# A change to a kernel

A Trainium2 kernel in raw Bass. Each change is traced through the code before it is run; then its result is given, and at the end why.

## The inputs

From the reference program:

~~~python
D_MODEL = 1024
BATCH = 1
SEQ = 512
DEPTH = 1
DEC_BATCH = 8
DEC_SEQ = 4
PAST_LEN = 4096
PAGE_SIZE = 128
ML_HEADS = 4
ML_DK = 128
ML_DV = 128
GLA_HEADS = 4
GLA_DK = 64
GLA_DV = 128
GLA_RANK = 16
GLA_TAU = 16.0
MIX_WIDTH = ML_HEADS * ML_DV + GLA_HEADS * GLA_DV
CHUNK = 64
N_MEM = 256
XA_HEADS = 4
XA_DH = D_MODEL // XA_HEADS
D_FF = 2816
EPS = 1e-6
IN_SIZES = (ML_HEADS * ML_DK, ML_HEADS * ML_DK, ML_HEADS * ML_DV, ML_HEADS, ML_HEADS, ML_HEADS * ML_DV,
            GLA_HEADS * GLA_DK, GLA_HEADS * GLA_DK, GLA_HEADS * GLA_DV, GLA_RANK, GLA_HEADS * GLA_DV)
D_IN = sum(IN_SIZES)
kernel_name = 'hymba_mlstm_gla_macaron_memxattn_step'
~~~

The reference program's inputs, by name, type and shape:

~~~text
x_prompt: float32 [1, 512, 1024]
x_sample: float32 [8, 4, 1024]
mem_prompt: float32 [1, 256, 1024]
cache_mem_k: float32 [1, 8, 256, 4, 256]
cache_mem_v: float32 [1, 8, 256, 4, 256]
state_mlstm_c: float32 [1, 8, 4, 128, 128]
state_mlstm_n: float32 [1, 8, 4, 128]
state_mlstm_m: float32 [1, 8, 4]
state_gla_s: float32 [1, 8, 4, 64, 128]
ffn1_norm_g: float32 [1, 1024]
ffn1_w_gate: float32 [1, 1024, 2816]
ffn1_w_up: float32 [1, 1024, 2816]
ffn1_w_down: float32 [1, 2816, 1024]
mix_norm_g: float32 [1, 1024]
w_in: float32 [1, 1024, 3608]
mlstm_b_i: float32 [1, 4]
mlstm_b_f: float32 [1, 4]
mlstm_out_g: float32 [1, 512]
gla_w_a2: float32 [1, 16, 256]
gla_b_a: float32 [1, 256]
gla_out_g: float32 [1, 512]
w_out: float32 [1, 1024, 1024]
xattn_norm_g: float32 [1, 1024]
mem_norm_g: float32 [1, 1024]
xattn_w_q: float32 [1, 1024, 1024]
xattn_w_k: float32 [1, 1024, 1024]
xattn_w_v: float32 [1, 1024, 1024]
xattn_w_o: float32 [1, 1024, 1024]
ffn2_norm_g: float32 [1, 1024]
ffn2_w_gate: float32 [1, 1024, 2816]
ffn2_w_up: float32 [1, 1024, 2816]
ffn2_w_down: float32 [1, 2816, 1024]
final_norm_g: float32 [1024]
~~~

## The kernel

This version passes the check below. Parts that the changes do not touch are left out, as marked.

~~~python
import concourse.bass as bass
from concourse import mybir
from contextlib import ExitStack
D = 1024
ND = D // 128
TP, B, TS = 512, 8, 4
NS = B * TS
T = TP + NS
HT = T // 2
FF = 2816
NF = FF // 128
H, DK, DV, GK = 4, 128, 128, 64
L = 128
NC = TP // L
MEM = 256
EPS = 1e-6
# ... lines 17 to 19 left out
Z_GA, Z_GATE, Z_GQ, Z_GK, Z_GV, Z_MQ, Z_MK, Z_MV, Z_MO, Z_GG, NZ = 0, 1, 2, 4, 6, 10, 14, 18, 22, 26, 30
COL_MQ, COL_MI, COL_MF, COL_MO, COL_GQ, COL_GA, COL_GG = 0, 1536, 1540, 1544, 2056, 3080, 3096
C_ID, C_ONE, C_LEVEL, C_CAUSAL = 0, 128, 256, 256 + (LEVELS + 1) * 64
C_RESTART = C_CAUSAL + 128
C_SCAUSAL = C_RESTART + T
C_OWN = C_SCAUSAL + NS
# ... lines 26 to 31 stand in the diff
def build(nc, a, o):
    ctx = ExitStack()
    with ctx:
        sems = {}
        def sem(name):
            if name not in sems:
                sems[name] = ctx.enter_context(nc.semaphore(name))
            return sems[name]
        base = (nc.sbuf_base + 63) // 64 * 64
        AT_X = base
        AT_XN = AT_X + ND * T * 4
# ... lines 43 to 46 left out
        def at(name, shape, offset, dt=F32):
            size = 4
            for n in shape[1:]:
                size *= n
            assert offset + size <= END, name
            return nc.alloc_sbuf_tensor_at(name, shape, dt, offset=offset), (offset + size + 31) // 32 * 32
        x, _ = at("x", [128, ND, T], AT_X)
        xn_hi, p = at("xn_hi", [128, ND, T], AT_XN, F32R)
        xn_lo, _ = at("xn_lo", [128, ND, T], p, F32R)
# ... lines 56 to 59 left out
        for n in range(4):
            t_, p = at(f"raw{n}", [128, UNIT], p)
            raw.append(t_)
        for n in range(2):
            t_, p = at(f"w_hi{n}", [128, UNIT], p, F32R)
            w_hi.append(t_)
            t_, p = at(f"w_lo{n}", [128, UNIT], p, F32R)
# ... lines 67 to 70 left out
        gains, p = at("gains", [128, N_GAIN], p)
        rinv, p = at("rinv", [128, T], p)
        acc, p = at("acc", [128, T], p)
        sq, sig, hf = [], [], []
        AT_SQ = p
        for n in range(2):
            t_, p = at(f"sq{n}", [128, T], p)
            sq.append(t_)
            t_, p = at(f"sig{n}", [128, T], p)
            sig.append(t_)
            t_, p = at(f"hf{n}", [128, T], p)
# ... lines 82 to 99 left out
        for n in range(2):
            t_, p = at(f"kv_out{n}", [128, 2, 512], p)
            kv_out.append(t_)
# ... lines 103 to 111 left out
        for n in range(2):
            t_, p = at(f"lv_q{n}", [128, 2, T], p)
            lv_q.append(t_)
            t_, p = at(f"lv_k{n}", [128, 2, T], p)
            lv_k.append(t_)
# ... lines 117 to 119 left out
        lv_tmp, p = at("lv_tmp", [128, NC, H, 64], p)
        assert p <= AT_SQ + 6 * T * 4
        p = AT_XN
        v_tok, p = at("v_tok", [128, H, DV], p)
        kw_tok, p = at("kw_tok", [128, H, DK], p)
        gk_tok, p = at("gk_tok", [128, 2, 128], p)
        gv_tok, p = at("gv_tok", [128, H, DV], p)
        ew, p = at("ew", [128, H, L], p)
        pw, p = at("pw", [128, H, L], p)
        q_in, p = at("q_in", [128, H, L], p)
        den, p = at("den", [128, H, L], p)
        ucol, p = at("ucol", [128, 2 * H], p)
        il, p = at("il", [128, H], p)
        ring = []
        for n in range(3):
            t_, p = at(f"ring{n}", [128, B, DV], p)
            ring.append(t_)
# ... lines 137 to 140 left out
        s_n2, p = at("s_n2", [128, B, H], p)
        assert p <= AT_XN + 28672, p - AT_XN
        c_st, p = at("c_st", [128, H, DV], AT_XN + 28672)
        n_st, p = at("n_st", [128, H, 128], p)
# ... lines 145 to 154 stand in the diff
        p = AT_H
        xq, p = at("xq", [128, ND, T], p)
        kv = []
        for n in range(KV_RING):
            t_, p = at(f"kv{n}", [128, 2, D], p)
            kv.append(t_)
        kT = []
        for n in range(2):
            t_, p = at(f"kT{n}", [128, ND, MEM], p)
            kT.append(t_)
        prob, probT = [], []
        for n in range(2):
            t_, p = at(f"prob{n}", [128, H, MEM], p)
            prob.append(t_)
            t_, p = at(f"probT{n}", [128, ND, 128], p)
            probT.append(t_)
# ... lines 171 to 178 left out
        ps = ctx.enter_context(nc.psum_tensor("ps", [128, 8, 512], F32))
        gg_sig = [sq[0], sig[0], sq[1], sig[1]]
# ... lines 181 to 187 left out
        ones = const[:, C_ONE:C_ONE + 128]
# ... lines 189 to 194 left out
        def pair(buf):
            q = 2 * (buf % 4)
            return ps[:, q:q + 2, 0:HT]
# ... lines 198 to 206 stand in the diff
        B_N2 = B_DN1 + ND
        U_IN, B_IN = U_DN1 + 3 * ND, B_N2 + 1
        U_OUT, B_OUT = U_IN + NZ, B_IN + NZ
# ... lines 210 to 226 left out
        DN_K = [(0, 8), (8, 15), (15, 22)]
# ... lines 228 to 231 left out
        def _(sp):
# ... lines 233 to 237 left out
            def load(slot, src, free):
# ... lines 239 to 241 left out
                dst = raw[slot][:, 0:kts * cols].rearrange("p (k c) -> p k c", k=kts)
                sp.dma_start(dst, src).then_inc(raw_ready[slot], 16)
# ... lines 244 to 254 left out
            def load_down(n, u0):
                with sp.Fori(0, 2) as i:
                    for k in range(12):
                        lo, hi = DN_K[k % 3]
# ... lines 259 to 282 left out
        def _(pool):
            steps = [0]
            def link(ins):
                steps[0] += 1
                ins.then_inc(sem("pool_chain"), 1)
                pool.wait_ge(sem("pool_chain"), steps[0])
# ... lines 289 to 296 left out
            for n in range(4):
                pool.wait_ge(sem("evac"), (1, 2, 4, 5)[n])
                dst = (mem_k_out, mem_v_out)[n // 2][:, :, 512 * (n % 2):512 * (n % 2) + 512]
                pool.dma_start(dst, kv_out[n % 2][:, :, :]).then_inc(sem(f"kv_stored{n % 2}"), 16)
# ... lines 301 to 311 left out
            def load_state(n):
                src = c_in[n] if n < H else s_in[n - H]
                pool.dma_start(ring[n % 3][:, :, :], src).then_inc(sem(f"state_in{n % 3}"), 16)
# ... lines 315 to 322 left out
            for c in range(NC + 1):
                pool.wait_ge(sem("w_exp"), c + 1)
                if c < NC:
                    pool.tensor_tensor(ew[:, :, :], ew[:, :, :], causal.unsqueeze(1).broadcast_to([128, H, L]),
                                       ALU.mult).then_inc(sem("w_masked"), 1)
# ... lines 328 to 331 left out
            pool.wait_ge(sem("chunk_done"), NC)
            pool.wait_ge(sem("gla_out"), NC)
# ... lines 334 to 344 left out
            for n in range(H + 2):
                pool.wait_ge(sem("upd_free"), (1, 2, 3, 4, 6, 8)[n])
                dst = c_out[n] if n < H else s_out[n - H]
                pool.dma_start(dst, ring[n % 3][:, :, :]).then_inc(sem(f"state_out{n % 3}"), 16)
# ... lines 349 to 356 left out
            pool.sem_inc(sem("mixer_stored"), 1)
            for n in range(18):
                if n == 0:
                    pool.wait_ge(sem("ym_lo"), 8)
# ... lines 361 to 367 left out
                if n < 2:
                    src = (mem_k_out, mem_v_out)[n]
                else:
                    src = (a["cache_mem_k"], a["cache_mem_v"])[n // 10][0, (n - 2) % 8]\
                        .rearrange("(mb p) h d -> p mb (h d)", p=128)
                pool.dma_start(kv[n % KV_RING][:, :, :], src).then_inc(sem(f"kv_in{n % KV_RING}"), 16)
# ... lines 374 to 380 left out
        def _(act):
# ... lines 382 to 384 left out
            def link(ins):
                steps[0] += 1
                ins.then_inc(sem("act_chain"), 1)
                act.wait_ge(sem("act_chain"), steps[0])
            def split(u0, i=0, per=0):
# ... lines 390 to 392 left out
                act.activation(w_hi[u0 % 2][:, :], raw[u0 % 4][:, :], ACT.Copy).then_inc(sem("hi_done"), 1)
            def square(r, src, ready, value, i=0, per=0):
                act.wait_ge(ready, value)
                if r >= 2:
# ... lines 397 to 402 stand in the diff
                act.activation(rinv[:, :], sig[0][:, :], ACT.Exp, scale=-0.5).then_inc(sem("norm_inv"), 1)
            def norm_hi(g, d):
                act.wait_ge(sem("xf_done"), 8 * g + d + 1)
                act.activation(xn_hi[:, d, :], hf[d % 2][:, :], ACT.Copy).then_inc(sem("xnh_done"), 1)
            def norm(g, buf):
                norm_inverse(g, buf)
                for d in range(ND):
                    norm_hi(g, d)
            act.dma_start(mem_gain[:, :], a["mem_norm_g"][0].rearrange("(n p) -> n p", p=128))\
               .then_inc(sem("mem_gain_in"), 16)
            rows_of = [("ffn1_norm_g", G_FFN1, 8), ("mix_norm_g", G_MIX, 8), ("xattn_norm_g", G_XA, 8),
                       ("ffn2_norm_g", G_FFN2, 8), ("final_norm_g", G_FIN, 8),
                       ("mem_norm_g", G_MEM, 8), ("mlstm_out_g", G_ML, 4), ("gla_out_g", G_GLA, 4), ("gla_b_a", G_BA, 2)]
            for name, g, n in rows_of:
                src = a[name] if name == "final_norm_g" else a[name][0]
                act.dma_start(gain_rows[g:g + n, :], src.rearrange("(n p) -> n p", p=128))\
                    .then_inc(sem("gains_in"), 16)
            act.wait_ge(sem("mem_in"), 16)
            for mb in range(2):
                link(act.activation(mem_sq[:, :], mem_nat[:, mb, :], ACT.Square, accum_out=mem_r[:, 0, mb:mb + 1]))
            act.activation(mem_r[:, 1, :], mem_r[:, 0, :], ACT.Sqrt, bias=EPS, scale=1.0 / D)\
               .then_inc(sem("mem_root"), 1)
            act.wait_ge(sem("mem_f_done"), ND)
            act.activation(mem_hi[:, :, :], mem_f[:, :, :], ACT.Copy).then_inc(sem("mem_hi_done"), 1)
            split(0)
            split(1)
            def kv_evac(n, buf, last_unit):
# ... lines 430 to 432 left out
                act.activation(kv_out[n % 2][:, 0, :], ps[:, 2 * (buf % 4), :], ACT.Copy, scale=mem_r[:, 0, 0:1])
                act.activation(kv_out[n % 2][:, 1, :], ps[:, 2 * (buf % 4) + 1, :], ACT.Copy,
                               scale=mem_r[:, 0, 1:2]).then_inc(evac, 1)
            act.wait_ge(sem("mem_r_done"), 1)
            for u in range(16):
                if u == 3:
# ... lines 439 to 457 stand in the diff
                        if k % 2 == 0:
                            act.wait_ge(pe_unit, i * 4 + (u0 + k + 1))
                            act.wait_ge(evac, i * 4 + (b0 + k - 2))
                            act.activation(halves(sig[j][:, :]), pair(b0 + k), ACT.Sigmoid)\
                               .then_inc(sem("sig_done"), 1)
                            split(u0 + k + 2, i, 4)
                        else:
                            split(u0 + k + 2, i, 4)
                            act.wait_ge(evac, i * 4 + (b0 + k + 1))
                            act.activation(h_hi[:, bass.ds(i * 2 + j, 1), :].rearrange("p a t -> p (a t)"),
                                           hf[j][:, :], ACT.Copy).then_inc(sem("hh_done"), 1)
            def ffn_down(u0, b0, r0, last):
                def body(i, splits):
                    for k in range(12):
                        if k % 3 == 2:
                            d = k // 3
                            square(r0 + d, x[:, bass.ds(i * 4 + d, 1), :].rearrange("p a t -> p (a t)"), evac,
# ... lines 475 to 477 left out
                if last:
                    body(0, 12)
                    for k in range(12):
                        if k % 3 == 2:
                            d = k // 3
                            square(r0 + 4 + d, x[:, 4 + d, :], evac, b0 + 4 + d + 1)
# ... lines 484 to 488 left out
            def residual(u0, b0, r0):
                with act.Fori(0, 2) as i:
                    for k in range(4):
                        square(r0 + k, x[:, bass.ds(i * 4 + k, 1), :].rearrange("p a t -> p (a t)"), evac,
                               i * 4 + (b0 + k + 1), i, 4)
                        split(u0 + k + 2, i, 4)
            act.wait_ge(sem("kv_stored0"), 32)
            act.wait_ge(sem("kv_stored1"), 32)
# ... lines 497 to 502 stand in the diff
                act.activation(lv_e[:, :, :], lv_e[:, :, :], ACT.Exp, scale=-1.0 / TAU).then_inc(sem("lv_exp"), 1)
            for k in range(NZ):
                split(U_IN + k + 2)
                if k == S_DECAY:
                    act.wait_ge(sem("y_decay"), 1)
                    link(act.activation(lv_e[:, :, :], decay[:, :, :], ACT.Abs))
                    link(act.activation(lv_e[:, :, :], lv_e[:, :, :], ACT.Exp, scale=-1.0))
                    act.activation(lv_e[:, :, :], lv_e[:, :, :], ACT.Ln, bias=1.0).then_inc(sem("log_decay"), 1)
                if k in S_DIFF:
                    level_exp(S_DIFF.index(k) + 1)
                if k == S_SUM:
                    act.wait_ge(sem("lv_qk"), LEVELS + 1)
                    act.activation(lv_e[:, :, :], decay[:, :, :], ACT.Exp, scale=1.0 / TAU).then_inc(sem("in_exp"), 1)
                if k == S_IN:
                    act.wait_ge(sem("in_diff"), 1)
                    act.activation(lv_e[:, :, :], lv_e[:, :, :], ACT.Exp, scale=1.0 / TAU).then_inc(sem("in_exp"), 1)
                if k == S_GATE:
                    act.wait_ge(sem("y_rows"), 1)
                    link(act.activation(rows[:, R_T, :], rows[:, R_W, :], ACT.Abs))
                    link(act.activation(rows[:, R_T, :], rows[:, R_T, :], ACT.Exp, scale=-1.0))
                    act.activation(rows[:, R_T, :], rows[:, R_T, :], ACT.Ln, bias=1.0).then_inc(sem("log_rows"), 1)
                if k == S_ROWS + 1:
                    act.wait_ge(sem("rows_made"), 1)
                    for dst, src, scale in ((R_WI, R_WI, 1.0), (R_EM, R_M, -1.0), (R_WL, R_WL, 1.0)):
                        act.activation(rows[:, dst, :], rows[:, src, :], ACT.Exp, scale=scale)\
                           .then_inc(sem("rows_exp"), 1)
            act.wait_ge(evac, B_IN + NZ)
            act.activation(z[:, Z_MO:Z_MO + 4, :], z[:, Z_MO:Z_MO + 4, :], ACT.Sigmoid)
# ... lines 531 to 536 stand in the diff
                act.wait_ge(sem("pe_a"), 9 * c + 7)
                act.activation(v_tok[0:n, :, :], ps[0:n, 5, :].rearrange("p (h v) -> p h v", h=H), ACT.Copy)\
                   .then_inc(sem("tok_done"), 1)
                act.wait_ge(sem("pe_a"), 9 * c + 8)
                act.activation(gk_tok[0:n, :, :], ps[0:n, 6, 0:256].rearrange("p (h v) -> p h v", h=2), ACT.Copy)\
                   .then_inc(sem("tok_done"), 1)
                act.wait_ge(sem("pe_a"), 9 * c + 9)
                act.activation(gv_tok[0:n, :, :], ps[0:n, 7, :].rearrange("p (h v) -> p h v", h=H), ACT.Copy)\
                   .then_inc(sem("tok_done"), 1)
# ... lines 546 to 587 stand in the diff
                for k in range(4):
                    split(U_XQ + k + 2, i, 4)
            def exp_rows(n_mx, heads, scores, dst):
                for h in range(heads):
                    ins = act.activation(dst(h), scores(h), ACT.Exp, bias=xmx[:, h:h + 1], scale=1.0 / 16,
# ... lines 593 to 595 left out
            act.activation(kT[0][:, 0:4, :], ps[:, 0:2, :].rearrange("p b (k m) -> p (b k) m", k=2), ACT.Copy)\
               .then_inc(sem("kT_act"), 1)
            for tb in range(NC):
# ... lines 599 to 605 left out
                act.activation(xn_hi[:, :, tb * 128:tb * 128 + 128],
                               ps[:, q:q + 2, :].rearrange("p b (k t) -> p (b k) t", k=4), ACT.Copy)\
                   .then_inc(sem("av_hi"), 1)
            for b in range(B):
# ... lines 610 to 612 left out
                act.activation(kT[(b + 1) % 2][:, 0:4, :], k_banks(2 * b), ACT.Copy).then_inc(sem("kT_act"), 1)
# ... lines 614 to 616 left out
            act.activation(xn_hi[:, :, TP:T], ps[:, 5, 0:ND * NS].rearrange("p (k t) -> p k t", k=ND), ACT.Copy)\
# ... lines 618 to 630 left out
        def _(dve):
            pe_unit, evac = sem("pe_unit"), sem("evac")
            steps = [0]
            def link(ins):
                steps[0] += 1
                ins.then_inc(sem("dve_chain"), 1)
                dve.wait_ge(sem("dve_chain"), steps[0])
            def split(u0, i=0, per=0):
                dve.wait_ge(sem("hi_done"), i * per + (u0 + 1))
                dve.tensor_tensor(w_lo[u0 % 2][:, :], raw[u0 % 4][:, :], w_hi[u0 % 2][:, :].bitcast(F32),
                                  ALU.subtract).then_inc(sem("lo_done"), 1)
            def add_square(r, i=0, per=0):
                dve.wait_ge(sem("sq_done"), i * per + (r + 1))
                if not (r == 0):
                    dve.wait_ge(sem("acc_done"), i * per + r)
                dve.tensor_tensor(acc[:, :], acc[:, :], sq[r % 2][:, :], ALU.add).then_inc(sem("acc_done"), 1)
            def norm_scale(g, gain, d):
                if d == 0:
                    dve.wait_ge(sem("norm_inv"), g + 1)
                if d == 2:
                    dve.memset(acc[:, :], 0.0)
                if d < ND:
                    if d >= 2:
                        dve.wait_ge(sem("xnl_done"), 8 * g + d - 1)
                    dve.scalar_tensor_tensor(out=hf[d % 2][:, :], in0=x[:, d, :],
                                             scalar=gains[:, gain + d:gain + d + 1], in1=rinv[:, :], op0=ALU.mult,
                                             op1=ALU.mult).then_inc(sem("xf_done"), 1)
                if d >= 1:
                    dve.wait_ge(sem("xnh_done"), 8 * g + d)
                    dve.tensor_tensor(xn_lo[:, d - 1, :], hf[(d - 1) % 2][:, :], xn_hi[:, d - 1, :].bitcast(F32),
                                      ALU.subtract).then_inc(sem("xnl_done"), 1)
            def norm(g, gain):
                for d in range(ND + 1):
                    norm_scale(g, gain, d)
            link(dve.memset(acc[:, :], 0.0))
            dve.wait_ge(sem("gain_mm"), 1)
            link(dve.tensor_copy(gains[:, G_MEM:G_MEM + 8], ps[:, 7, 0:8]))
            for d in range(ND):
                dve.wait_ge(sem("memT_mm"), 2 * (d // 2) + 2)
                dve.tensor_scalar(mem_f[:, d, :], ps[:, d // 2, MEM * (d % 2):MEM * (d % 2) + MEM],
                                  gains[:, G_MEM + d:G_MEM + d + 1], None, ALU.mult).then_inc(sem("mem_f_done"), 1)
# ... lines 672 to 674 left out
            dve.tensor_tensor(mem_lo[:, :, :], mem_f[:, :, :], mem_hi[:, :, :].bitcast(F32), ALU.subtract)\
# ... lines 676 to 678 left out
            for u in range(16):
                split(u + 2)
                if u < ND:
                    q = 4 + 2 * (u % 2)
                    dve.wait_ge(sem("xT_mm"), u + 1)
                    dve.tensor_copy(x[:, u, 0:TP], ps[:, q, :])
# ... lines 685 to 699 stand in the diff
                    for k in range(4):
                        j = k // 2
                        if k % 2 == 0:
                            dve.wait_ge(sem("sig_done"), i * 2 + (p0 + j + 1))
                            dve.tensor_tensor(halves(sig[j][:, :]), pair(b0 + k), halves(sig[j][:, :]), ALU.mult)\
                               .then_inc(evac, 1)
                            split(u0 + k + 2, i, 4)
                        else:
                            dve.wait_ge(pe_unit, i * 4 + (u0 + k + 1))
                            dve.wait_ge(evac, i * 4 + (b0 + k))
                            dve.tensor_tensor(halves(hf[j][:, :]), pair(b0 + k), halves(sig[j][:, :]), ALU.mult)\
# ... lines 711 to 714 left out
                            dve.tensor_tensor(h_lo[:, fb, :].rearrange("p a t -> p (a t)"), hf[j][:, :],
                                              h_hi[:, fb, :].bitcast(F32).rearrange("p a t -> p (a t)"),
                                              ALU.subtract).then_inc(sem("hl_done"), 1)
            def add_block(d, buf, scale):
                dve.scalar_tensor_tensor(out=halves(x[:, d, :].rearrange("p a t -> p (a t)")), in0=pair(buf),
                                         scalar=scale, in1=halves(x[:, d, :].rearrange("p a t -> p (a t)")),
                                         op0=ALU.mult, op1=ALU.add).then_inc(evac, 1)
# ... lines 722 to 764 left out
            def level_diff(n):
                half = 1 << (n - 1)
                if n >= 2:
                    dve.wait_ge(sem("lv_qk"), n - 1)
                if half <= 16:
                    dst = lv_e[:, :, :].rearrange("p f t -> p (f t)").rearrange("p (b t) -> p b t", t=2 * half)
                    src = decay[:, :, :].rearrange("p f t -> p (f t)").rearrange("p (b t) -> p b t", t=2 * half)
                    dve.tensor_tensor(dst, src, src[:, :, half - 1:half].broadcast_to(list(src.shape)),
                                      ALU.subtract).then_inc(sem("lv_diff"), 1)
                else:
                    dst = lv_e[:, :, 0:TP].rearrange("p f (b t) -> p f b t", t=2 * half)
                    src = decay[:, :, 0:TP].rearrange("p f (b t) -> p f b t", t=2 * half)
                    dve.tensor_tensor(dst, src, src[:, :, :, half - 1:half].broadcast_to(list(src.shape)),
                                      ALU.subtract).then_inc(sem("lv_diff"), 1)
# ... lines 779 to 788 left out
            def level_masked(m):
# ... lines 790 to 792 left out
                for r in range(2):
                    dst = (lv_acc if m == 0 else lv_tmp)[:, :, r::2, :]
                    src = ps[:, 4 + 2 * (m % 2) + r, :].rearrange("p (c k t) -> p c k t", c=NC, k=2)
# ... lines 796 to 822 left out
            def into_chunk():
# ... lines 824 to 828 left out
                for n in range(2):
                    src = decay[:, n, 0:TP].rearrange("p (c t) -> p c t", c=NC)
                    dve.tensor_tensor(lv_e[:, n, 0:TP].rearrange("p (c t) -> p c t", c=NC),
                                      src[:, :, L - 1:L].broadcast_to([128, NC, L]), src, ALU.subtract)
                    src = decay[:, n, TP:T].rearrange("p (b t) -> p b t", b=B)
# ... lines 834 to 869 left out
            for k in range(NZ):
                dve.wait_ge(pe_unit, U_IN + k + 1)
                dve.tensor_copy(halves(z[:, k, :]), pair(B_IN + k if k < Z_GV else k % 2)).then_inc(evac, 1)
# ... lines 873 to 903 left out
            def chunk_weights(c, n):
# ... lines 905 to 924 left out
                dve.scalar_tensor_tensor(out=pw[0:n, :, 0:n], in0=ps[0:n, 3, 0:H * n]
                                         .rearrange("p (h t) -> p h t", h=H), scalar=DK ** -0.5,
                                         in1=ew[0:n, :, 0:n], op0=ALU.mult, op1=ALU.mult).then_inc(sem("p_done"), 1)
            def chunk_heads(c, n):
# ... lines 929 to 938 left out
                dve.tensor_tensor(z[:, Z_MQ:Z_MQ + H, t0:t0 + n],
                                  ps[:, 0, 0:H * n].rearrange("p (h t) -> p h t", h=H), den[:, :, 0:n], ALU.mult)\
                   .then_inc(sem("heads_done"), 1)
            for c in range(NC):
# ... lines 943 to 953 left out
                else:
                    for h in range(H):
                        dve.scalar_tensor_tensor(out=c_st[:, h, :], in0=c_st[:, h, :], scalar=il[:, h:h + 1],
                                                 in1=ps[:, 4, h * DV:(h + 1) * DV], op0=ALU.mult, op1=ALU.add)
                        dve.scalar_tensor_tensor(out=n_st[:, h, :], in0=n_st[:, h, :], scalar=il[:, h:h + 1],
                                                 in1=ps[:, 5, h * 128:(h + 1) * 128], op0=ALU.mult, op1=ALU.add)
                        r = 64 * (h % 2)
                        ins = dve.scalar_tensor_tensor(out=s_st[r:r + 64, h, :], in0=s_st[r:r + 64, h, :],
                                                 scalar=e_last[r:r + 64, h // 2, c:c + 1],
                                                 in1=ps[r:r + 64, 6, h * DV:(h + 1) * DV], op0=ALU.mult, op1=ALU.add)
                ins.then_inc(sem("chunk_done"), 1)
                dve.wait_ge(sem("chunk_done"), c + 1)
# ... lines 966 to 968 left out
            link(dve.tensor_copy(s_n[:, :, :], ps[:, 6, 300:300 + NS].rearrange("p (b h) -> p b h", b=B)))
            dve.tensor_tensor(s_qn[:, :, :].rearrange("p h (b t) -> p h b t", b=B),
                              q_in[:, :, 0:NS].rearrange("p h (b t) -> p h b t", b=B),
                              s_n[:, :, :].rearrange("p b h -> p h b").unsqueeze(3).broadcast_to([128, H, B, TS]),
                              ALU.mult).then_inc(sem("qn_done"), 1)
# ... lines 974 to 977 left out
            def own_values(u):
                if u >= 2:
                    dve.wait_ge(sem("upd_mm"), u - 1)
                src = (v_tok if u < H else gv_tok)[0:NS, u % H, :]
                dve.tensor_tensor(v_own[u % 2][:, :, :], src.unsqueeze(1).broadcast_to([NS, B, DV]),
                                  own.unsqueeze(2).broadcast_to([NS, B, DV]), ALU.mult).then_inc(sem("v_own"), 1)
# ... lines 984 to 991 stand in the diff
                link(dve.tensor_tensor(st[:, :, :], st[:, :, :], il_s[:, h, :].unsqueeze(2).broadcast_to([128, B, DV]),
                                       ALU.mult))
                dve.wait_ge(sem("upd_mm"), h + 1)
                q = 4 + 2 * (h % 2)
                dve.tensor_tensor(in_banks(st[:, :, :]), ps[:, q:q + 2, :], in_banks(st[:, :, :]), ALU.add)\
                   .then_inc(sem("upd_free"), 1)
            dve.wait_ge(sem("nnew_mm"), 1)
            link(dve.tensor_tensor(s_n2[:, :, :], s_n[:, :, :], il_s.rearrange("p h b -> p b h"), ALU.mult))
            dve.tensor_tensor(s_n2[:, :, :].rearrange("p b h -> p h b"),
                              ps[:, 3, 256:256 + H * B].rearrange("p (h b) -> p h b", h=H),
                              s_n2[:, :, :].rearrange("p b h -> p h b"), ALU.add).then_inc(sem("n2_done"), 1)
# ... lines 1003 to 1011 stand in the diff
                                       e_last[r:r + 64, h // 2, NC:NC + B].unsqueeze(2).broadcast_to([64, B, DV]),
                                       ALU.mult))
                dve.wait_ge(sem("upd_mm"), u + 1)
# ... lines 1015 to 1037 stand in the diff
                for k in range(4):
                    dve.wait_ge(pe_unit, i * 4 + (U_XQ + k + 1))
                    dve.tensor_copy(halves(xq[:, bass.ds(i * 4 + k, 1), :].rearrange("p a t -> p (a t)")),
                                    pair(B_XQ + k)).then_inc(evac, 1)
                    split(U_XQ + k + 2, i, 4)
            def softmax_max(scores, heads):
                link(dve.tensor_reduce(xmx[:, 8:8 + heads], scores, AX.X, ALU.max))
                dve.tensor_scalar(xmx[:, 0:heads], xmx[:, 8:8 + heads], -1.0 / 16, None, ALU.mult)\
                   .then_inc(sem("x_max"), 1)
            def softmax_scale(k, pr, heads):
                dve.wait_ge(sem("x_exp"), k + 1)
                link(dve.reciprocal(xmx[:, 8:8 + heads], xmx[:, 4:4 + heads]))
                for h in range(heads):
                    ins = dve.tensor_scalar(pr[:, h, :], pr[:, h, :], xmx[:, 8 + h:9 + h], None, ALU.mult)
# ... lines 1052 to 1055 left out
            link(dve.memset(q_pad[:, :, :, :], 0.0))
            for h in range(H):
                for par in range(2):
                    row = 16 * par + TS * h
                    ins = dve.tensor_copy(q_pad[:, 2 * h:2 * h + 2, par::2, row:row + TS],
                                          xq[:, 2 * h:2 * h + 2, TP:T].rearrange("p k (b t) -> p k b t", b=B)
# ... lines 1062 to 1095 left out
            dve.tensor_tensor(xn_lo[:, :, TP:T], ps[:, 5, 0:ND * NS].rearrange("p (k t) -> p k t", k=ND),
                              xn_hi[:, :, TP:T].bitcast(F32), ALU.subtract).then_inc(sem("av_lo"), 1)
# ... lines 1098 to 1102 left out
            for d in range(ND):
                dve.scalar_tensor_tensor(out=yf[:, d, :], in0=x[:, d, :], scalar=gains[:, G_FIN + d:G_FIN + d + 1],
                                         in1=rinv[:, :], op0=ALU.mult, op1=ALU.mult).then_inc(sem("yf_done"), 1)
        @block.tensor
        def _(pe):
            pe_unit, evac, lo_done = sem("pe_unit"), sem("evac"), sem("lo_done")
            def mm(out, lhsT, rhs, start=True, stop=True):
                return pe.matmul(out, lhsT, rhs, start=start, stop=stop)
# ... lines 1111 to 1119 left out
            def transpose_x(d):
# ... lines 1121 to 1124 left out
                if d >= 2:
                    pe.wait_ge(sem("x_made"), d - 1)
# ... lines 1127 to 1130 left out
                if d == ND - 1:
                    pe.wait_ge(sem("x_made"), d)
# ... lines 1133 to 1135 left out
            def norm(g, buf):
                pe.wait_ge(sem("acc_done"), 8 * (g + 1))
                if buf >= 4:
                    pe.wait_ge(evac, buf - 3)
                mm(pair(buf)[:, 0, :], ones, acc[:, 0:HT])
                mm(pair(buf)[:, 1, :], ones, acc[:, HT:T]).then_inc(sem("norm_mm"), 1)
            pe.wait_ge(sem("mem_lo_done"), 1)
# ... lines 1143 to 1149 stand in the diff
                buf = (0, 1, 3, 4)[u // 4]
                if u == 12:
                    pe.wait_ge(evac, 1)
                for kt in range(2):
                    k = 2 * (u % 4) + kt
                    cols = slice(512 * kt, 512 * kt + 512)
                    for mb in range(2):
                        dst, toks = ps[:, 2 * (buf % 4) + mb, :], slice(128 * mb, 128 * mb + 128)
                        mm(dst, mem_hi[:, k, toks], w_hi[u % 2][:, cols], k == 0, False)
                        mm(dst, mem_hi[:, k, toks], w_lo[u % 2][:, cols], False, False)
                        ins = mm(dst, mem_lo[:, k, toks], w_hi[u % 2][:, cols], False, k == 7)
# ... lines 1161 to 1163 left out
            def unit(u, buf, hi, lo, k0, nk, first, last, only=None):
                for j in (range(nk) if only is None else (only,)):
                    wh = w_hi[u % 2][:, 128 * j:128 * j + 128]
                    wl = w_lo[u % 2][:, 128 * j:128 * j + 128]
                    for n, (w, m) in enumerate(((wh, hi), (wh, lo), (wl, hi))):
                        for half in range(2):
                            ins = mm(ps[:, 2 * (buf % 4) + half, 0:HT], w, m[:, k0 + j, half * HT:(half + 1) * HT],
# ... lines 1171 to 1196 left out
            def ffn_down(n, u0, b0):
                pe.wait_ge(sem("hl_done"), NF * (n + 1))
                with pe.Fori(0, 2) as i:
                    for k in range(12):
# ... lines 1201 to 1203 left out
                        lo, hi = DN_K[k % 3]
# ... lines 1205 to 1209 left out
            def decay_product():
                pe.wait_ge(evac, B_IN + Z_GV)
# ... lines 1212 to 1217 left out
            def level_scores(n):
                if n == 0:
                    q_, k_ = z[:, Z_GQ:Z_GQ + 2, :], z[:, Z_GK:Z_GK + 2, :]
                    pe.wait_ge(evac, B_IN + Z_GV)
# ... lines 1222 to 1252 left out
            for k in range(2, NZ):
                pe.wait_ge(lo_done, U_IN + k + 1)
                pe.wait_ge(evac, B_IN + k - (3 if k < Z_GV else 1))
# ... lines 1256 to 1260 left out
            def chunk_first(c, n):
# ... lines 1262 to 1267 left out
                else:
                    pe.wait_ge(sem("heads_done"), c)
                    pe.wait_ge(sem("gla_out"), c)
# ... lines 1271 to 1283 left out
                if c:
                    pe.wait_ge(sem("chunk_done"), c)
# ... lines 1286 to 1294 left out
            for c in range(NC):
# ... lines 1296 to 1318 left out
                ins.then_inc(sem("gla_mm"), 1)
# ... lines 1320 to 1334 left out
            for h in range(H):
                mm(ps[:, 3, h * n:h * n + n], const[0:NS, C_ONE:C_ONE + 128], pw[0:n, h, 0:n], True, False)
                ins = mm(ps[:, 3, h * n:h * n + n], ones, s_qn[:, h, :], False, True)
            ins.then_inc(sem("den_mm"), 1)
            def update(u, keys):
                pe.wait_ge(sem("v_own"), u + 1)
                if u >= 2:
                    pe.wait_ge(sem("upd_free"), u - 1)
                q = 4 + 2 * (u % 2)
                vo = v_own[u % 2][:, :, :].rearrange("p b v -> p (b v)")
                mm(ps[:, q, :], keys, vo[:, 0:512])
                mm(ps[:, q + 1, :], keys, vo[:, 512:1024]).then_inc(sem("upd_mm"), 1)
            for h in range(H):
                pe.wait_ge(sem(f"state_in{h % 3}"), 16 * (h // 3 + 1))
                mm(ps[:, 0, h * n:h * n + n], v_tok[0:n, h, :], pw[0:n, h, 0:n], True, False)
                for b in range(B):
                    s = h * n + TS * b
                    ins = mm(ps[:, 0, s:s + TS], ring[h % 3][:, b, :], q_in[:, h, TS * b:TS * b + TS], False,
# ... lines 1353 to 1356 left out
            for h in range(H):
                ins = mm(ps[:, 3, 256 + h * B:256 + h * B + B], kw_tok[0:n, h, :], own)
            ins.then_inc(sem("nnew_mm"), 1)
            pe.wait_ge(sem("n2_done"), 1)
# ... lines 1361 to 1366 stand in the diff
                for r in range(2):
                    h = 2 * pr + r
                    mm(ps[:, 1, h * n:h * n + n], gv_tok[0:n, h, :], s_a[:, h, :], True, False)
                    for b in range(B):
                        s = h * n + TS * b
                        ins = mm(ps[:, 1, s:s + TS], ring[slot][:, b, :], s_q[:, r, pr, TS * b:TS * b + TS], False,
                                 b == B - 1)
# ... lines 1374 to 1389 stand in the diff
            def k_ready(n):
                pe.wait_ge(sem("kT_act"), n)
                pe.wait_ge(sem("kT_dve"), n)
# ... lines 1393 to 1400 left out
            def scores(tb):
# ... lines 1402 to 1404 left out
                for h in range(H):
                    for dd in range(2):
                        ins = mm(ps[:, q + h // 2, MEM * (h % 2):MEM * (h % 2) + MEM],
# ... lines 1408 to 1428 left out
            def transpose_sample_k(b):
                buf = b + 2
                pe.wait_ge(sem(f"kv_in{buf % KV_RING}"), 16 * (buf // KV_RING + 1))
                for half in range(2):
                    n = 2 * b + half
                    if n >= 3:
                        pe.wait_ge(sem("kT_dve" if half == 0 else "kT_act"), (n - 3) // 2 + 2)
# ... lines 1436 to 1495 left out
def _constants(np):
# ... lines 1497 to 1500 left out
    for n in range(LEVELS + 1):
        if n == 0:
            mask = s == t
        else:
            half = 1 << (n - 1)
# ... lines 1506 to 1535 left out
~~~

## The check

Each version is built for the chip and then run in the instruction-level simulator with its race detector on. The run must end, and the outputs must be finite and agree with the reference within bounds. A version can fail by a data race, a semaphore race, a deadlock, NaN or inf, wrong values, a read of memory that it has not written, or a refusal by the build. The simulator fills memory that was never written with NaN and refuses most reads of bytes that still belong to an earlier tile. The race detector takes semaphore waits and drains, with what follows from them, as order. Queue order serves between TensorE's matmuls and transposes, except in the row-tile case below; on another engine it does not order a compute instruction's write after an earlier compute instruction's read, whatever the distance. It also counts as data races, when nothing orders them, two engines on one PSUM bank and 32-partition quadrant, reads included; two matmuls from different row tiles of one tiling mode into one bank and quadrant; and two Pool instructions in which different Q7 cores both read or both write the same 16 partitions, the cores being counted from each operand's start partition. A wait on an engine's compute instruction covers its earlier compute instructions. Most reads of SBUF or PSUM bytes last written under another tensor's name are refused, padding included.

## Change 1, to the kernel above

~~~diff
--- before.py
+++ after.py
@@ -26,6 +26,7 @@
 N_CONST = C_OWN + B
 G_FFN1, G_MIX, G_XA, G_MEM, G_FFN2, G_FIN, G_ML, G_GLA, G_BA, N_GAIN = 0, 8, 16, 24, 32, 40, 48, 52, 56, 58
 KV_RING = 5
+LOG_EXP = "natural_log_exp_and_others"
 UNIT = 1024
 F32, F32R = mybir.dt.float32, mybir.dt.float32r
 ALU, ACT, AX = mybir.AluOpType, mybir.ActivationFunctionType, mybir.AxisListType
@@ -145,10 +146,14 @@
         s_st, p = at("s_st", [128, H, DV], p)
         assert p <= AT_H
         p = AT_H + NZ * T * 4 + 8 * T * 4 + 2 * T * 4
+        hinv = []
         v_own = []
         for n in range(2):
             t_, p = at(f"v_own{n}", [NS, B, DV], p)
             v_own.append(t_)
+        for n in range(2):
+            t_, p = at(f"hinv{n}", [128, 2, TP], p)
+            hinv.append(t_)
         s_nrow, _ = at("s_nrow", [NS, DK], AT_H + NZ * T * 4 + 8 * T * 4)
         s_nrow2, _ = at("s_nrow2", [NS, DK], AT_H + NZ * T * 4 + 8 * T * 4 + 512)
         s_q, _ = at("s_q", [128, 2, 2, NS], AT_H + NZ * T * 4 + 8 * T * 4 + 1024)
@@ -198,9 +203,14 @@
         def k_banks(n):
             q = (0, 2, 5)[n % 3]
             return ps[:, q:q + 2, :].rearrange("p b (k m) -> p (b k) m", k=2)
+        def head(j):
+            return z[:, Z_MQ + j, :] if j < H else z[:, Z_GV + j - H, :]
+        def heads_of(tile, n):
+            return tile[:, H * NS * n:H * NS * (n + 1)].rearrange("p (h t) -> p h t", h=H)
         def halves(t2d):
             return t2d.rearrange("p (h t) -> p h t", h=2)
         U_KV, B_KV = 0, 0
+        U_N1 = 10
         B_N1 = 2
         U_UP1, B_UP1 = 16, 5
         U_DN1, B_DN1 = U_UP1 + 2 * NF, B_UP1 + 2 * NF
@@ -397,6 +407,7 @@
                     act.wait_ge(sem("acc_done"), i * per + (r - 1))
                 act.activation(sq[r % 2][:, :], src, ACT.Square).then_inc(sem("sq_done"), 1)
             def norm_inverse(g, buf):
+                act.preload_act_table_set(LOG_EXP)
                 act.wait_ge(sem("norm_mm"), g + 1)
                 act.activation(halves(sig[0][:, :]), pair(buf), ACT.Ln, bias=EPS, scale=1.0 / D).then_inc(evac, 1)
                 act.wait_ge(evac, buf + 1)
@@ -439,19 +450,21 @@
                     kv_evac(0, 0, 3)
                 if u == 7:
                     kv_evac(1, 1, 7)
-                if u == 9:
+                if u == U_N1:
                     norm_inverse(0, B_N1)
                 if u == 11:
                     kv_evac(2, 3, 11)
                 if u == 15:
                     kv_evac(3, 4, 15)
                 split(u + 2)
-                if u < ND:
-                    square(u, x[:, u, :], sem("x_made"), u + 1)
-                if u >= 9:
-                    norm_hi(0, u - 9)
-            norm_hi(0, ND - 1)
+                if 1 <= u <= ND:
+                    square(u - 1, x[:, u - 1, :], sem("x_made"), u)
+                if u >= U_N1:
+                    norm_hi(0, u - U_N1)
+            for d in range(16 - U_N1, ND):
+                norm_hi(0, d)
             def ffn_up(n, u0, b0):
+                act.preload_act_table(ACT.Sigmoid)
                 with act.Fori(0, NF // 2) as i:
                     for k in range(4):
                         j = k // 2
@@ -497,6 +510,7 @@
             ffn_up(0, U_UP1, B_UP1)
             ffn_down(U_DN1, B_DN1, 8, False)
             norm(1, B_N2)
+            act.preload_act_table_set(LOG_EXP)
             def level_exp(n):
                 act.wait_ge(sem("lv_diff"), n)
                 link(act.activation(lv_e[:, :, :], lv_e[:, :, :], ACT.Abs))
@@ -531,6 +545,7 @@
             act.wait_ge(sem("levels_done"), 1)
             for j in range(4):
                 act.activation(gg_sig[j][:, :], z[:, Z_GG + j, :], ACT.Sigmoid).then_inc(sem("gg_sig"), 1)
+            act.preload_act_table_set(LOG_EXP)
             def chunk(c, n):
                 act.wait_ge(sem("w_arg"), c + 1)
                 act.activation(ew[0:n, :, 0:n], ew[0:n, :, 0:n], ACT.Exp).then_inc(sem("w_exp"), 1)
@@ -546,42 +561,45 @@
                 act.wait_ge(sem("den_mm"), c + 1)
                 act.activation(den[:, :, 0:n], ps[:, 3, 0:H * n].rearrange("p (h t) -> p h t", h=H), ACT.Abs)\
                    .then_inc(sem("den_abs"), 1)
-                if c < NC:
-                    act.wait_ge(sem("gla_mm"), c + 1)
-                else:
-                    act.wait_ge(sem("o_s"), H)
+                if c == NC:
+                    return
+                act.wait_ge(sem("gla_mm"), c + 1)
                 act.activation(z[:, Z_GV:Z_GV + H, c * L:c * L + n],
-                               ps[:, 7 if c < NC else 1, 0:H * n].rearrange("p (h t) -> p h t", h=H), ACT.Copy)\
+                               ps[:, 7, 0:H * n].rearrange("p (h t) -> p h t", h=H), ACT.Copy)\
                    .then_inc(sem("gla_out"), 1)
             for c in range(NC):
                 chunk(c, L)
             chunk(NC, NS)
-            act.wait_ge(sem("chunk_done"), NC + 1)
-            act.wait_ge(sem("gla_out"), NC + 1)
-            def head(j):
-                return z[:, Z_MQ + j, :] if j < H else z[:, Z_GV + j - H, :]
-            def head_square(j):
-                if j >= 2:
-                    act.wait_ge(sem("hn_mm"), j - 1)
-                act.activation(sq[j % 2][:, :], head(j), ACT.Square).then_inc(sem("hn_sq"), 1)
-            head_square(0)
+            act.wait_ge(sem("heads_done"), NC + 1)
+            def head_squares(n):
+                for j in (2 * n, 2 * n + 1):
+                    if n:
+                        act.wait_ge(sem("hn_mm"), j - 1)
+                    act.activation(sq[j % 2][:, 0:TP], head(j)[:, 0:TP], ACT.Square).then_inc(sem("hn_sq"), 1)
+            def head_inverse(n, mms, src, dst):
+                act.wait_ge(sem("hn_mm"), mms)
+                act.activation(dst, src, ACT.Ln, bias=EPS, scale=1.0 / DV).then_inc(sem("hn_root"), 1)
+                act.wait_ge(sem("hn_root"), n + 1)
+                act.activation(dst, dst, ACT.Exp, scale=-0.5).then_inc(sem("hn_inv"), 1)
+            head_squares(0)
+            for n in range(H):
+                if n + 1 < H:
+                    head_squares(n + 1)
+                if n >= 2:
+                    act.wait_ge(sem("hn_y"), 2 * n - 2)
+                head_inverse(n, 2 * n + 2, ps[:, 2:4, :], hinv[n % 2][:, :, :])
+            act.wait_ge(sem("o_s"), H)
+            link(act.activation(z[:, Z_GV:Z_GV + H, TP:T], ps[:, 1, 0:H * NS].rearrange("p (h t) -> p h t", h=H),
+                                ACT.Copy))
+            for n, zb in enumerate((Z_MQ, Z_GV)):
+                ins = act.activation(heads_of(sq[0], n), z[:, zb:zb + H, TP:T], ACT.Square)
+            ins.then_inc(sem("hn_sq"), 1)
+            act.wait_ge(sem("hn_y"), 2 * H)
+            head_inverse(H, 2 * H + 1, ps[:, 2, 0:2 * H * NS], sig[0][:, 0:2 * H * NS])
+            act.wait_ge(sem("mixer_stored"), 1)
+            act.wait_ge(sem("hn_y"), 2 * H + 1)
             for j in range(2 * H):
-                if j + 1 < 2 * H:
-                    head_square(j + 1)
-                act.wait_ge(sem("hn_mm"), j + 1)
-                if j >= 2:
-                    act.wait_ge(sem("hn_y"), j - 1)
-                act.activation(halves(sig[j % 2][:, :]), pair(j), ACT.Ln, bias=EPS, scale=1.0 / DV)\
-                   .then_inc(sem("hn_root"), 1)
-                act.wait_ge(sem("hn_root"), j + 1)
-                act.activation(sig[j % 2][:, :], sig[j % 2][:, :], ACT.Exp, scale=-0.5).then_inc(sem("hn_inv"), 1)
-                if j == 1:
-                    act.wait_ge(sem("mixer_stored"), 1)
-                if j >= 1:
-                    act.wait_ge(sem("hn_y"), j)
-                    act.activation(xn_hi[:, j - 1, :], head(j - 1), ACT.Copy).then_inc(sem("ym_hi"), 1)
-            act.wait_ge(sem("hn_y"), 2 * H)
-            act.activation(xn_hi[:, 7, :], head(7), ACT.Copy).then_inc(sem("ym_hi"), 1)
+                act.activation(xn_hi[:, j, :], head(j), ACT.Copy).then_inc(sem("ym_hi"), 1)
             residual(U_OUT, B_OUT, 16)
             norm(2, B_N3)
             with act.Fori(0, 2) as i:
@@ -685,15 +703,15 @@
                     dve.tensor_copy(x[:, u, TP:T], ps[:, q + 1, 0:NS]).then_inc(sem("x_made"), 1)
                     if u >= 1:
                         add_square(u - 1)
-                if u == ND - 1:
-                    add_square(u)
+                if u == ND:
+                    add_square(u - 1)
                     dve.wait_ge(sem("gain_mm"), 2)
                     dve.tensor_copy(gains[:, :], ps[:, 5, 256:256 + N_GAIN]).then_inc(sem("gains_made"), 1)
                     dve.wait_ge(sem("gains_made"), 1)
-                if u >= 9:
-                    norm_scale(0, G_FFN1, u - 9)
-            norm_scale(0, G_FFN1, ND - 1)
-            norm_scale(0, G_FFN1, ND)
+                if u >= U_N1:
+                    norm_scale(0, G_FFN1, u - U_N1)
+            for d in range(16 - U_N1, ND + 1):
+                norm_scale(0, G_FFN1, d)
             def ffn_up(n, u0, b0):
                 p0 = NF * n
                 with dve.Fori(0, NF // 2) as i:
@@ -984,8 +1002,10 @@
             def in_banks(t3d):
                 return t3d.rearrange("p b v -> p (b v)").rearrange("p (k f) -> p k f", k=2)
             dve.wait_ge(sem("tok_done"), 3 * c + 3)
+            own_values(0)
             for h in range(H):
-                own_values(h)
+                if h + 1 < H:
+                    own_values(h + 1)
                 st = ring[h % 3]
                 dve.wait_ge(sem(f"state_in{h % 3}"), 16 * (h // 3 + 1))
                 dve.wait_ge(sem("num_s"), h + 1)
@@ -1003,9 +1023,25 @@
             dve.wait_ge(sem("n2_mm"), 1)
             dve.tensor_copy(s_nrow2[:, :], ps[0:NS, 3, 384:384 + DK]).then_inc(sem("n_new"), 1)
             chunk_heads(c, n)
+            def gated(j, lo, hi):
+                og = z[:, Z_MO + j, lo:hi] if j < H else z[:, Z_GG + j - H, lo:hi]
+                gc = G_ML + j if j < H else G_GLA + j - H
+                return dve.scalar_tensor_tensor(out=head(j)[:, lo:hi], in0=head(j)[:, lo:hi],
+                                                scalar=gains[:, gc:gc + 1], in1=og, op0=ALU.mult, op1=ALU.mult)
+            def prompt_heads(n):
+                for j in (2 * n, 2 * n + 1):
+                    dve.wait_ge(sem("hn_sq"), j + 1)
+                    ins = gated(j, 0, TP)
+                link(ins)
+                dve.wait_ge(sem("hn_inv"), n + 1)
+                for j in (2 * n, 2 * n + 1):
+                    dve.tensor_tensor(head(j)[:, 0:TP], head(j)[:, 0:TP], hinv[n % 2][:, j % 2, :], ALU.mult)\
+                       .then_inc(sem("hn_y"), 1)
+            own_values(H)
             for h in range(H):
                 u, r, st = H + h, 64 * (h % 2), ring[(H + h // 2) % 3]
-                own_values(u)
+                if h + 1 < H:
+                    own_values(u + 1)
                 dve.wait_ge(sem(f"state_in{(H + h // 2) % 3}"), 32)
                 dve.wait_ge(sem("o_s"), 2 * (h // 2) + 2)
                 link(dve.tensor_tensor(st[r:r + 64, :, :], st[r:r + 64, :, :],
@@ -1015,23 +1051,21 @@
                 q = 4 + 2 * (u % 2)
                 dve.tensor_tensor(in_banks(st[r:r + 64, :, :]), ps[r:r + 64, q:q + 2, :],
                                   in_banks(st[r:r + 64, :, :]), ALU.add).then_inc(sem("upd_free"), 1)
-            dve.wait_ge(sem("upd_free"), 2 * H)
-            dve.sem_inc(sem("chunk_done"), 1)
-            def head(j):
-                return z[:, Z_MQ + j, :] if j < H else z[:, Z_GV + j - H, :]
-            for j in range(2 * H + 1):
-                if j < 2 * H:
-                    og = z[:, Z_MO + j, :] if j < H else z[:, Z_GG + j - H, :]
-                    gc = G_ML + j if j < H else G_GLA + j - H
-                    dve.wait_ge(sem("hn_sq"), j + 1)
-                    link(dve.scalar_tensor_tensor(out=head(j), in0=head(j), scalar=gains[:, gc:gc + 1], in1=og,
-                                                  op0=ALU.mult, op1=ALU.mult))
-                    dve.wait_ge(sem("hn_inv"), j + 1)
-                    dve.tensor_tensor(head(j), head(j), sig[j % 2][:, :], ALU.mult).then_inc(sem("hn_y"), 1)
-                if j >= 1:
-                    dve.wait_ge(sem("ym_hi"), j)
-                    dve.tensor_tensor(xn_lo[:, j - 1, :], head(j - 1), xn_hi[:, j - 1, :].bitcast(F32), ALU.subtract)\
-                       .then_inc(sem("ym_lo"), 1)
+                if h:
+                    prompt_heads(h - 1)
+            prompt_heads(H - 1)
+            dve.wait_ge(sem("hn_sq"), 2 * H + 1)
+            for j in range(2 * H):
+                ins = gated(j, TP, T)
+            link(ins)
+            dve.wait_ge(sem("hn_inv"), H + 1)
+            for n, zb in enumerate((Z_MQ, Z_GV)):
+                ins = dve.tensor_tensor(z[:, zb:zb + H, TP:T], z[:, zb:zb + H, TP:T], heads_of(sig[0], n), ALU.mult)
+            ins.then_inc(sem("hn_y"), 1)
+            for j in range(2 * H):
+                dve.wait_ge(sem("ym_hi"), j + 1)
+                dve.tensor_tensor(xn_lo[:, j, :], head(j), xn_hi[:, j, :].bitcast(F32), ALU.subtract)\
+                   .then_inc(sem("ym_lo"), 1)
             residual(U_OUT, B_OUT, 16)
             norm(2, G_XA)
             with dve.Fori(0, 2) as i:
@@ -1143,7 +1177,7 @@
             for u in range(16):
                 if u == 8:
                     pe.wait_ge(sem("x_made"), ND)
-                if u == 9:
+                if u == U_N1:
                     pe.wait_ge(sem("gains_made"), 1)
                     norm(0, B_N1)
                 pe.wait_ge(lo_done, u + 1)
@@ -1361,6 +1395,11 @@
             pe.transpose(ps[0:NS, 3, 384:384 + DK], s_n2[:, :, :].rearrange("p b h -> p (b h)"), ident)\
               .then_inc(sem("n2_mm"), 1)
             pe.wait_ge(sem("il_s_done"), 1)
+            def head_sum(n, dst, squares):
+                pe.wait_ge(sem("hn_sq"), n + 1)
+                if n >= 2:
+                    pe.wait_ge(sem("hn_root"), n // 2)
+                mm(dst, ones, squares).then_inc(sem("hn_mm"), 1)
             for pr in range(2):
                 slot = (H + pr) % 3
                 pe.wait_ge(sem(f"state_in{slot}"), 32)
@@ -1374,16 +1413,10 @@
                     ins.then_inc(sem("o_s"), 1)
                 for r in range(2):
                     update(H + 2 * pr + r, gk_tok[0:n, pr, :])
-            pe.wait_ge(sem("chunk_done"), NC + 1)
-            pe.wait_ge(sem("gla_out"), NC + 1)
-            for j in range(2 * H):
-                pe.wait_ge(sem("hn_sq"), j + 1)
-                if j >= 4:
-                    pe.wait_ge(sem("hn_root"), j - 3)
-                for half in range(2):
-                    ins = mm(pair(j)[:, half, :], ones, sq[j % 2][:, half * HT:(half + 1) * HT])
-                ins.then_inc(sem("hn_mm"), 1)
-            pe.wait_ge(sem("hn_root"), 2 * H)
+                    for j in (4 * pr + 2 * r, 4 * pr + 2 * r + 1):
+                        head_sum(j, ps[:, 2 + j % 2, :], sq[j % 2][:, 0:TP])
+            head_sum(2 * H, ps[:, 2, 0:2 * H * NS], sq[0][:, 0:2 * H * NS])
+            pe.wait_ge(sem("hn_root"), H + 1)
             blocks(U_OUT, B_OUT, 2, sem("ym_lo"), 0)
             norm(2, B_N3)
             blocks(U_XQ, B_XQ, 2, sem("xnl_done"), 16)
~~~

### Trace

1. Hunks in order.
   - `LOG_EXP` string.
   - New `hinv0/1` [128,2,512] behind `v_own`.
   - `head`, `heads_of`, `U_N1 = 10`.
   - Table preloads on ScalarE.
   - First norm moves from u=9 to u=10, with squares one unit later.
   - ScalarE `chunk(NC)` returns before the GLA copy. `chunk_done` NC+1 and `gla_out` NC+1 disappear.
   - Head norm splits into a prompt part (banks 2,3, `hinv`) and a sample part (bank 2, `sig[0]`). `hn_sq`, `hn_mm`, `hn_root`, `hn_inv`, `hn_y` get new counts.
   - `own_values` runs one unit ahead.
   - `prompt_heads` is interleaved with the GLA state update.
   - PE gets `head_sum`.

2. Space. T=544, so `hinv` starts at AT_H + 40·2176 + 8192 = AT_H+95232 and ends at AT_H+103424. `h_hi/h_lo`, if two [128,22,T] tiles, would need 95744. What sits behind them, and END, are in left-out lines, so a sum cannot be formed. `s_nrow`, `s_nrow2`, `s_q` end at AT_H+84224, below `v_own`. This stays an open risk, not a shown fault.

3. First norm, squares. ScalarE at u runs `square(u - 1, ..., u)` for u=1..8. VectorE copies x at u and adds square u-1 at u=1..7, then the last at `u == ND`. For u=1: VectorE made x 0 at u=0, ScalarE squares it at u=1, VectorE adds it at u=1. For u=8: square(7) waits for `x_made` 8, made at u=7. `acc_done` reaches 8 at VectorE's u=8. PE at u=10 waits for `gains_made` and `acc_done` 8. VectorE's u=8 needs split(10), whose buffers were last used by unit 8, which PE issues before unit 10. No cycle.

4. First norm, banks. `norm(0, 2)` writes banks 4,5. Were they still being read? x copies end at u=7, the gains copy from bank 5 ends before `gains_made`, and PE waits for that. Units 8 to 11 use buf 3, banks 6,7. The evac order is kv 0, kv 1, norm (3), kv 2 at u=11, kv 3 at u=15, so `wait_ge(evac, buf + 1)` = 3 still matches.

5. First norm, tails. ScalarE does `norm_hi` 0..5 in the loop and `range(6, 8)` afterwards. VectorE does 0..5, then `range(6, 9)`. All eight blocks and the final low part are covered. The `acc` memset at d=2 follows `norm_inv`, which follows the ones-matmul.

6. Preloads. All stand outside `Fori` bodies. The Trainium skill's page "ScalarE: Activation LUTs" says `natural_log_exp_and_others` holds both Exp and Ln, and that cheap functions are in every set; loads are otherwise placed before an activation that needs one. The names of the two builder calls cannot be checked here.

7. Removed waits. ScalarE formerly waited for `chunk_done` NC+1 and `gla_out` NC+1. Does `head_squares` now read unordered values? Mixer heads come from VectorE `heads_done`, waited to NC+1. GLA heads, columns 0:TP, were written by ScalarE itself. The last such copy precedes the NC `den_abs` activation. `chunk_heads` takes `den` from that step, but its wait is left out. If that wait is on `den_abs`, `heads_done` covers the copy. `hn_mm` gives a second path for square timing. The printed Pool waits on `chunk_done` and `gla_out` ask only for NC.

8. Sum banks. `head_sum(0)` and `(1)` write banks 2 and 3. Bank 3 was read by `den_abs`, by the `s_n2` addition and by the `s_nrow2` copy. All precede `heads_done` NC+1, after which ScalarE issues the squares, and PE waits for `hn_sq` n+1. For n=2,3 PE waits for `hn_root` 1; for n=6 for 3; for n=8 for 4. Each covers the Ln reading both banks. Updates use banks 4 to 7 and o_s uses bank 1, so no bank is shared.

9. `sq` reuse. `head_squares(1)` waits for `hn_mm` 1 and 2 before rewriting sq[0], sq[1]; the last pair waits for 5 and 6. The sample square rewrites sq[0] after `head_inverse(3)` waited for `hn_mm` 8. `residual` rewrites it after `hn_mm` 9.

10. `hinv`. Ln writes all 1024 columns first, under that name. Exp in place waits for `hn_root` n+1. VectorE reads after `hn_inv` n+1. Reuse at n=2 waits for `hn_y` 2, at n=3 for 4: exactly the readers of tiles 0 and 1.

11. Is there a cycle among PE, ScalarE and VectorE?
    - PE `update(4)` needs `v_own` 5 and `upd_free` 3, both earlier.
    - VectorE h=0: own 5 needs `upd_mm` 4; its state needs `upd_mm` 5. PE then does sums 0,1.
    - PE `update(5)`: `v_own` 6, `upd_free` 4. Sums 2,3 need `hn_root` 1; ScalarE's squares 2,3 need `hn_mm` 1,2.
    - VectorE h=1: own 6 needs `upd_mm` 5, state needs 6, then `prompt_heads(0)` needs `hn_inv` 1.
    - PE `update(6)`: `v_own` 7 issued at the start of h=1, `upd_free` 5. Sums 4,5 need `hn_root` 2; `head_inverse(1)` has no `hn_y` wait.
    - VectorE h=2: own 7, `upd_mm` 7, `prompt_heads(1)`, `hn_inv` 2.
    - PE `update(7)`: `upd_free` 6 from h=1. Sums 6,7 need `hn_root` 3; `head_inverse(2)` needs `hn_y` 2.
    - VectorE h=3: `upd_mm` 8, `prompt_heads(2)`, then `prompt_heads(3)` with `hn_inv` 4, which needs `hn_y` 4.
    Every wait points backwards.

12. `own_values` ahead in the first loop: h=1 issues own 2 after `upd_mm` 1, h=2 own 3 after `upd_mm` 2. Two `v_own` slots, and the wait u-1 covers update u-2. Unit 4 is issued once, before the second loop.

13. Sample part. ScalarE waits for `o_s` 4, copies bank 1 to z columns TP:T and links, so the square sees it. Each block has 4·32=128 columns; `heads_of` 0 and 1 fill 0:256 of sq[0], the matmul width. `hn_sq` becomes 9. VectorE gates in place after 9, links the last, waits for `hn_inv` 5 and multiplies by sig[0]. `hn_y` becomes 9.

14. Values. The order is gain, gate, inverse root of the ungated squares: squares are read before gating, closed by `hn_sq` j+1. Scale 1/DV and exponent -0.5 match the old formula.

15. `xn_hi` overlays tokens and rings. ScalarE waits for `mixer_stored` and `hn_y` 9 before the copy, and VectorE's low parts follow `ym_hi`. PE waits for `hn_root` 5 before `blocks`, with `ym_lo` for its operands.

16. Weighing. Printed waits close the order, the banks and the counts. The riskiest new access is the Ln into `hinv`, closed for reuse by `act.wait_ge(sem("hn_y"), 2 * n - 2)`. Its placement against the buffers behind AT_H is unseen, and overlap there would show as a race or a refusal. The forecast is a pass, with that reservation.

Verdict before the run: it passes the check (chance of passing: 66 in 100).

### Result

The version failed with a data race.

~~~text
RaceCondition: Single-core race (core 0)
WRITE(hinv0_122) without proper synchronization with prior op WRITE(raw0_54) that updates raw_ready0 to 480, but this WRITE only waited on raw_ready0 >= 464. The prior op is SDMA packets on HWDGE queue of SP (qSPDynamicHW) engines 0,1,2,3,4,5,6,7,8,9,10,11,12,13,14,15 (#120 on engine 0).
Prior Instruction I-479 :  SP DMACopy out=[dt.float32@raw0_54_set:[[1024, 128], [128, 8], [1, 128]], R64[SP_bcreg0_lo:SP_bcreg0_hi]] in=[dt.float32@in_w_out_set:R[SP_tmp_477][[1024, 128], [131072, 8], [1, 128]], R64[SP_bcreg0_lo:SP_bcreg0_hi]] queue=qSPDynamicHW mode=Copy oob_is_err=True cce_op=AluOpType.bypass single_packet=False ant_dge_precooked=True  update:S[raw_ready0]+=16
Current Instruction I-1413 : ACT Activation wait:S[hn_mm]>=2 out=[dt.float32@hinv0_122_set:[[1024, 128], [1, 1024]]] in=[dt.float32@ps_set+1024:[[4096, 128], [1, 1024]], 0.000001, 0.0078125, 0] func=ActivationFunctionType.Ln  update:S[hn_root]++1
~~~

## Trying a fix

The message sets the ScalarE Ln that writes `hinv0` after its wait `hn_mm` >= 2 against an SP load of `raw0` that brings `raw_ready0` to 480; ScalarE had seen only 464. So the two tiles share bytes. Step 2 put `hinv0` at AT_H+95232 and the end of two [128,22,T] tiles at AT_H+95744; `raw0` likely starts there, 512 bytes into `hinv0`. The lines `t_, p = at(f"hinv{n}", [128, 2, TP], p)` set this off, and `hinv1`, 4096 bytes further, likely has the same fault. Waiting would only let the inverses spoil prefetched weights. A repair must supply 8192 bytes dead from the first Ln to the last `hn_y`. Rows `Z_MV` to `Z_MV + 3` of `z` serve: their values already stand in `v_tok`, and no allocation is needed.

~~~diff
--- before.py
+++ after.py
@@ -147,12 +147,8 @@
         assert p <= AT_H
         p = AT_H + NZ * T * 4 + 8 * T * 4 + 2 * T * 4
-        hinv = []
         v_own = []
         for n in range(2):
             t_, p = at(f"v_own{n}", [NS, B, DV], p)
             v_own.append(t_)
-        for n in range(2):
-            t_, p = at(f"hinv{n}", [128, 2, TP], p)
-            hinv.append(t_)
         s_nrow, _ = at("s_nrow", [NS, DK], AT_H + NZ * T * 4 + 8 * T * 4)
         s_nrow2, _ = at("s_nrow2", [NS, DK], AT_H + NZ * T * 4 + 8 * T * 4 + 512)
@@ -212,4 +208,5 @@
         U_KV, B_KV = 0, 0
         U_N1 = 10
+        hinv = [z[:, Z_MV + 2 * n:Z_MV + 2 * n + 2, 0:TP] for n in range(2)]
         B_N1 = 2
         U_UP1, B_UP1 = 16, 5
~~~

The inverses no longer touch the weight buffers. Each view is two rows of 512 columns, disjoint from the heads and gates. The wait on `hn_mm` covers TensorE's earlier reads of the value rows, and `heads_done` covers VectorE's writes; `hn_y` still guards reuse, and `ym_lo` precedes the `kv` loads over these bytes. The risks are a left-out later reader of `Z_MV` and a second fault hidden behind this one. Neither shows in the printed lines, so a pass is likelier. Chance of passing: 80 in 100.

The patched version passed the check.

The run confirms that the patch cures the fault: the inverse roots leave the weight buffers, with no wait added and no overlap given up. "their values already stand in `v_tok`" is false of 0:TP: `v_tok` holds one chunk, its rows 0:NS by then the samples'; earlier chunks have used theirs. That `Z_MV` has no later reader, and where `raw0` starts, were guesses at left-out lines. The patched version was not run on a chip.

## Why change 1 failed

A write must be ordered after an earlier DMA write to the same bytes, whichever tile names them; the message applies that rule. The Trainium skill's DMA page agrees that data has landed only at the full increment. Before the change the roots stood in `sig`, and `v_own` ended at AT_H+95232, short of the likely start of `raw0`.

U_DN1 = 60, U_IN = 84 and U_OUT = 114, so unit 116 is the thirtieth load of slot 0, prefetched once unit 112 frees the slot. ScalarE's splits before the Ln stop at unit 115, so its last wait on slot 0 was for unit 112. The `hn_mm` wait does not supply the missing order.

A chip would be harmed too: by the code, `split(116)` comes only in `residual`, so Ln and Exp overwrite weights that have landed, or a late DMA overwrites the inverse roots (not run).

The trace in hindsight. Step 2 reached the place and let it go. It computed that `hinv` ends at AT_H+103424 and that `h_hi/h_lo` would need 95744, which is 7680 bytes less, then wrote that "a sum cannot be formed". The two figures stood side by side and were not compared; the question of what lies behind was put down to left-out lines, although the allocation of the `raw` tiles is printed, without its start.

The printed code suggests the answer. After `xn_lo, _`, the `raw` tiles are allocated from a running `p`, and `at` asserts only against END, so a tile past its region meets no refusal there. `h_hi` is indexed by `i * 2 + j` over NF // 2 trips, which gives its 22 blocks.

Step 10 checked `hinv` only against its own readers and writers, by name, and never against a prefetch DMA into shared bytes. Step 16 foresaw that an overlap "would show as a race or a refusal", yet its sentence "Printed waits close the order, the banks and the counts" is false: no wait orders the Ln into `hinv0` after the load of `raw0`. The `hn_y` wait that it names concerns reuse of `hinv` alone. The patched version keeps that wait and changes only the place.

To carry over. When a change appends a tile to a hand-placed region whose allocator asserts only the global end, compare the new end with the largest tile set in that region, and trace any prefetch DMA into the buffers that follow.
